# A change to a kernel

A Trainium2 kernel in raw Bass. Each change is traced through the code before it is run; then its result is given, and at the end why.

## The inputs

From the reference program:

~~~python
D_MODEL = 1024
BATCH = 1
SEQ = 256
DEPTH = 2
N_MIXERS = 2
N_A_LAYERS = (DEPTH + 1) // 2
N_B_LAYERS = DEPTH // 2
RMS_EPS = 1e-6
NEG_INF = -1e30
A_GROUPS = ((128, 1), (512, 4), (2048, 16))
A_N_GROUPS = len(A_GROUPS)
A_HEADS = 16
A_HEAD_DIM = D_MODEL // A_HEADS
A_WIDTH = A_HEADS * A_HEAD_DIM
A_IN_WIDTH = A_N_GROUPS * 3 * A_WIDTH
ROPE_THETA = 10000.0
B_HEADS = 4
B_KEY_DIM = D_MODEL // 2 // B_HEADS
B_VAL_DIM = D_MODEL // B_HEADS
B_QK_WIDTH = B_HEADS * B_KEY_DIM
B_V_WIDTH = B_HEADS * B_VAL_DIM
B_GATE_RANK = 16
B_GATE_TAU = 16.0
B_CHUNK = 64
B_IN_WIDTH = 2 * B_QK_WIDTH + 2 * B_V_WIDTH + 2 * B_GATE_RANK
FFN_HIDDEN = -(-8 * D_MODEL // (3 * 256)) * 256
DEPTH_2 = 1
CTX_LEN = 256
GRID_W = 64
ATTN_HEADS = 8
ATTN_KV_HEADS = 2
ATTN_GROUP = ATTN_HEADS // ATTN_KV_HEADS
HEAD_DIM = 128
ROPE_AXIS_DIM = HEAD_DIM // 2
Q_BLOCK = 128
GDN_HEADS = 8
GDN_DK = 128
GDN_DV = 128
GDN_CHUNK = 64
SHORT_CONV = 3
D_FF = 2816
FFN_CONV = 3
NORM_EPS = 1e-6
def setup_inputs(seed=0):
    out = dict(first_inputs(seed))
    for name, value in second_inputs(seed + 1).items():
        if name != "x":
            out[name + "_2"] = value
    return out
def setup_inputs(seed=0):
    import zlib
    import numpy as np
    out = dict(_drawn_inputs(seed))
    spreads = {}
    factors = {'a_q_norm': 8.0,
     'a_k_norm': 8.0,
     'b_gate_bias_f': 3.76,
     'b_gate_bias_b': 3.673,
     'b_out_norm': 15.504,
     'ctx_2': 19.087,
     'c_ctx_2': 10.196,
     'b_mod_2': 4.142,
     'q_norm_w_2': 200.0,
     'k_norm_w_2': 200.0,
     'a_log_2': 3.342,
     'gdn_norm_w_2': 41.039,
     'ffn_conv_b_2': 34.761}
    for name, (base, spread) in spreads.items():
        noise = np.random.default_rng([zlib.crc32(name.encode()), seed]).standard_normal(out[name].shape)
        drawn = base * np.exp(spread * noise) if base else spread * noise
        out[name] = jnp.asarray(drawn.astype(out[name].dtype))
    for name, factor in factors.items():
        out[name] = (out[name] * factor).astype(out[name].dtype)
    return out
~~~

## The kernel

This version passes the check below. Parts that the changes do not touch are left out, as marked.

~~~python
from contextlib import contextmanager
import concourse.bass as bass
from concourse import mybir
import numpy as np
F32 = mybir.dt.float32
F32R = mybir.dt.float32r
I32 = mybir.dt.int32
ALU = mybir.AluOpType
ACT = mybir.ActivationFunctionType
AX = mybir.AxisListType
P = 128
D = 1024
KT = D // P
# ... lines 14 to 16 left out
CW = 512
# ... lines 18 to 24 left out
CHUNK = 64
NCH = SEQ // CHUNK
FF = 2816
FT = FF // P
N_FFC = FF // 256
# ... lines 30 to 60 left out
    both = []
# ... lines 62 to 84 left out
        self.sem, self.by, self.n, self.counts = nc.alloc_semaphore("s_" + name), by, 0, newest
    def inc(self, ins):
        ins.then_inc(self.sem, 1)
        self.n += 1
        if self.counts:
            Signal.newest[self.by] = (self.sem, self.n)
# ... lines 91 to 136 left out
        i_ = act.activation(self.whi[:, h % NHI, k, :], self.raw[:, h % NRAW, k, :], ACT.Copy)
# ... lines 138 to 165 left out
def build(nc, ins, out, const_at, vec_at, row_at):
# ... lines 167 to 180 left out
    ps = nc.alloc_psum_tensor("ps", [P, 8, 512], F32)
# ... lines 182 to 185 left out
    grow = place("grow", [P, 2, D])
    gcol = place("gcol", [P, 2, KT])
# ... lines 188 to 209 left out
    class Carve:
        def __init__(self, start=0, end=arena_n, of=None, lead=0):
            self.at, self.end, self.lead = start, end + lead, lead
            self.of, self.zero = (wide, XS) if of is None else (of, 0)
        def __call__(self, *shape):
            n = int(np.prod(shape))
            at = self.zero + self.at + (GAP - self.lead if self.zero and self.at >= 0 else 0)
            v = self.of[:, at:at + n]
            self.at += n
            assert self.at <= self.end, (self.at, self.end)
            names = "abcdef"[:len(shape)]
            if len(shape) > 1:
                v = v.rearrange(f"p ({' '.join(names)}) -> p {' '.join(names)}", **dict(zip(names, shape)))
            return v
# ... lines 224 to 232 left out
    ident = const("ident")
# ... lines 234 to 270 left out
    def chunk_feat(chunk, banks, both=False, blocks=range(4), keep=False, stage=None, seq=0, between=None):
# ... lines 272 to 294 left out
    def chunk_pairs(chunk, bank, x, between=None):
# ... lines 296 to 309 left out
    class Split:
# ... lines 311 to 326 left out
        def on_pe(self, groups=range(KT // 2)):
            for g in groups:
                for j in range(2):
                    for t in range(TT):
                        i_ = pe.transpose(ps[:, self.banks[g], (j * 2 + t) * P:(j * 2 + t + 1) * P], self.src(t, 2 * g + j), ident)
                xs_tr.inc(i_)
# ... lines 333 to 342 left out
        def on_act(self, groups=range(KT // 2)):
            for g in groups:
                hs = self.half(0, g)
                if self.shift is not None:
                    act.wait_ge(xs_mod.sem, self.mod0 + g + 1)
                    i_ = act.activation(hs, self.staged(g), ACT.Copy)
                else:
                    act.wait_ge(xs_tr.sem, self.tr0 + g + 1)
                    if self.scale is None and self.perm is None:
                        i_ = act.activation(hs, self.view(g), ACT.Copy)
                    else:
                        for k in range(2):
                            by = 1.0 if self.scale is None else self.scale[:, 2 * g + k:2 * g + k + 1]
                            i_ = act.activation(self.put(hs[:, k]), self.seen(self.view(g)[:, k]), ACT.Copy, scale=by)
                xs_hi.inc(i_)
        def on_dve(self, groups=range(KT // 2)):
            if self.shift is not None:
                for g in groups:
                    dve.wait_ge(xs_tr.sem, self.tr0 + g + 1)
                    for k in range(2):
                        kk = 2 * g + k
                        i_ = dve.tensor_scalar(self.staged(g)[:, k], self.view(g)[:, k], self.scale[:, kk:kk + 1],
                                               self.shift[:, kk:kk + 1], ALU.mult, ALU.add)
                    xs_mod.inc(i_)
            for g in groups:
                hs, ls = self.half(0, g), self.half(1, g)
                dve.wait_ge(xs_hi.sem, self.hi0 + g + 1)
                if self.shift is not None:
                    i_ = dve.tensor_tensor(ls, self.staged(g), hs.bitcast(F32), ALU.subtract)
                elif self.scale is None and self.perm is None:
                    i_ = dve.tensor_tensor(ls, self.view(g), hs.bitcast(F32), ALU.subtract)
                else:
                    for k in range(2):
                        if self.scale is None:
                            i_ = dve.tensor_tensor(self.put(ls[:, k]), self.seen(self.view(g)[:, k]), self.put(hs[:, k].bitcast(F32)),
                                                   ALU.subtract)
                        else:
                            i_ = dve.scalar_tensor_tensor(self.put(ls[:, k]), self.seen(self.view(g)[:, k]), self.scale[:, 2 * g + k:2 * g + k + 1],
                                                          self.put(hs[:, k].bitcast(F32)), ALU.mult, ALU.subtract)
                xs_lo.inc(i_)
    nw_raw = Signal(nc, "dma", "narrow_in")
    x_in = [rows_in, nw_raw]
    def first_norm(scale, chunk):
# ... lines 386 to 392 left out
        def on_act():
            act.wait_ge(vs.sem, vs.n)
            act.activation(small[:, 5:6], eps_col, ACT.Sqrt)
            for t in range(TT):
                act.wait_ge(x_in[t].sem, 16)
                as_.inc(act.activation(sq, resid[:, t, :], ACT.Square, scale=D ** -0.5, accum_out=st[:, t:t + 1]))
                act.wait_ge(as_.sem, as_.n)
                st_rt.inc(act.activation(st[:, t:t + 1], st[:, t:t + 1], ACT.Sqrt, bias=eps_col))
            W.hi(chunk[0])
            act.wait_ge(first_in.sem, first_in.n)
            split.on_act()
            W.hi(chunk[1])
        def on_dve():
            for t in range(TT):
                dve.wait_ge(st_rt.sem, rt0 + t + 1)
                vs.inc(dve.reciprocal(st[:, t:t + 1], st[:, t:t + 1]))
                dve.wait_ge(vs.sem, vs.n)
                dve.wait_ge(x_in[t].sem, 16)
                st_ready.inc(dve.tensor_scalar(xn[:, t, :], resid[:, t, :], st[:, t:t + 1], None, ALU.mult))
            W.lo(chunk[0])
            dve.wait_ge(first_in.sem, first_in.n)
            split.on_dve()
            W.lo(chunk[1])
        def on_pe():
            pe.wait_ge(first_in.sem, first_in.n)
            for _ in range(8):
                pe.matmul(ps[:, 0, 0:P], ident, ident, start=True, stop=True)
            for t in range(TT):
                pe.wait_ge(st_ready.sem, sc0 + t + 1)
                split.tile_on_pe(t)
            for _ in range(16):
                pe.matmul(ps[:, 0, 0:P], ident, ident, start=True, stop=True)
        return load, on_act, on_dve, on_pe
    tile_ok = Signal(nc, "pe", "last_tile")
    added = Signal(nc, "dve", "tile_added")
    def last_tok(chunk, banks, seq, behind=None):
        for t, b in enumerate(banks):
            for s, half in enumerate(chunk):
# ... lines 431 to 433 left out
                for k in range(HK):
                    kk, t0 = s * HK + k, t * P
                    i_ = mm3(ps[:, b, :], xh(kk, t0, t0 + P, seq), xl(kk, t0, t0 + P, seq), wh[:, k, :], wl[:, k, :], kk == 0, kk == KT - 1)
# ... lines 437 to 447 left out
    class Norm:
        def __init__(self, start, scale, shift=None, perm=None, bank=0, to=None):
            c = Carve(start=start)
            self.bank, self.to = bank, to
# ... lines 452 to 454 left out
        def on_act(self, t, at):
            act.wait_ge(added.sem, at)
            as_.inc(act.activation(self.sq, resid[:, t, :], ACT.Square, scale=D ** -0.5, accum_out=self.st[:, t:t + 1]))
            act.wait_ge(as_.sem, as_.n)
            st_rt.inc(act.activation(self.st[:, t:t + 1], self.st[:, t:t + 1], ACT.Sqrt, bias=eps_col))
            self.root[t] = st_rt.n
        def on_dve(self, t):
            dve.wait_ge(st_rt.sem, self.root[t])
            vs.inc(dve.reciprocal(self.st[:, t:t + 1], self.st[:, t:t + 1]))
            dve.wait_ge(vs.sem, vs.n)
            st_ready.inc(dve.tensor_scalar(self.xn[:, t, :], resid[:, t, :], self.st[:, t:t + 1], None, ALU.mult))
            self.ready[t] = st_ready.n
        def split(self, last, ahead=None):
            parts = Split(lambda t, k: self.xn[:, t, k * P:(k + 1) * P], 0, self.stage, self.scale, self.shift, self.perm, self.bank, to=self.to)
# ... lines 469 to 471 left out
            for t in range(TT):
                pe.wait_ge(st_ready.sem, self.ready[t])
                parts.tile_on_pe(t)
                if ahead is None:
                    keep_warm((self.bank + 4) % 8, (2, 2 if self.shift is None else 4)[t])
            W.hi(last)
            parts.on_act()
            if ahead is not None:
                ahead(1)
                W.lo(last)
                parts.on_dve()
            else:
                parts.on_dve()
                W.lo(last)
    class Deferred:
        def __init__(self, start, scale, to, r, rb, hi0):
            c = Carve(start=start)
# ... lines 489 to 494 left out
        def group_pe(self, g, tiles):
            for t in tiles:
                for j in range(2):
                    i_ = pe.transpose(ps[:, 4 + g % 2, (j * 2 + t) * P:(j * 2 + t + 1) * P], resid[:, t, (2 * g + j) * P:(2 * g + j + 1) * P], ident)
# ... lines 499 to 515 left out
        def rows_pe(self):
            pe.wait_ge(st_ready.sem, self.ready)
            for t in range(TT):
                i_ = pe.matmul(ps[:, 6, t * P:(t + 1) * P], self.r[:, t:t + 1].to_broadcast([P, P]), ident, start=True, stop=True)
            tile_ok.inc(i_)
            self.rows_at = tile_ok.n
        def on_act(self, nxt):
            assert xs_hi.n == self.hi0
            self.parts.on_act((0, 1))
            W.hi(nxt[1])
            self.parts.on_act((2, 3))
            W.hi(nxt[2])
            for t in range(TT):
                act.wait_ge(added.sem, self.at + t + 2)
                as_.inc(act.activation(self.sq, resid[:, t, :], ACT.Square, scale=D ** -0.5, accum_out=self.r[:, t:t + 1]))
                act.wait_ge(as_.sem, as_.n)
            st_rt.inc(act.activation(self.r, self.r, ACT.Sqrt, bias=eps_col))
            self.root = st_rt.n
        def on_dve(self, nxt):
            W.lo(nxt[1])
            self.parts.on_dve((2, 3))
            W.lo(nxt[2])
            dve.wait_ge(st_rt.sem, self.root)
            st_ready.inc(dve.reciprocal(self.r, self.r))
            self.ready = st_ready.n
# ... lines 541 to 544 left out
    def first_rows(chunk, bank, t, seq, rows):
# ... lines 546 to 549 left out
        for k in rows:
            i_ = mm3(ps[:, bank, :], xh(k, t * P, (t + 1) * P, seq), xl(k, t * P, (t + 1) * P, seq), wh[:, k, :], wl[:, k, :], k == 0, False)
        return i_
    def second_rows(chunk, bank, t, seq, rows):
# ... lines 554 to 556 left out
        for k in rows:
            mm3(ps[:, bank, :], xh(HK + k, t * P, (t + 1) * P, seq), xl(HK + k, t * P, (t + 1) * P, seq), wh[:, k, :], wl[:, k, :], False, False)
    def add_product(chunks, b0, b1, seq, nxt, norm, gate=None, tmp=None, rows=range(HK)):
        a0, deferred = added.n, isinstance(norm, Deferred)
        def on_pe():
            chunk_tok(chunks[0], (b0, b0 + 1), (2 * seq, 2 * seq + 1), (1,), rows=rows)
            last_tok(chunks[1], (b1, b1 + 1), seq, (norm.early_pe, norm.tile_0_pe) if deferred else None)
        def on_act():
            for h in (*chunks[1], nxt[0]):
                W.hi(h)
            if deferred:
                norm.on_act(nxt)
                return
            for t in range(TT):
                norm.on_act(t, a0 + t + 1)
# ... lines 572 to 604 left out
        return on_pe, on_act, on_dve
    nw_hi = Signal(nc, "act", "narrow_hi")
    nw_lo, nw_out = Signal(nc, "dve", "narrow_lo"), Signal(nc, "pe", "narrow_out")
    def narrow(srcs, raw_, halves, bank, n, m=32, seq=0):
# ... lines 609 to 613 left out
        def on_act():
            act.wait_ge(nw_raw.sem, n_in)
            nw_hi.inc(act.activation(halves[:, 0], raw_, ACT.Copy))
        def on_dve():
            dve.wait_ge(nw_raw.sem, n_in)
            dve.wait_ge(nw_hi.sem, lo_at)
            nw_lo.inc(dve.tensor_tensor(halves[:, 1], raw_, halves[:, 0].bitcast(F32), ALU.subtract))
        def on_pe():
            pe.wait_ge(nw_lo.sem, lo_at)
            wait_xs(0)
            wait_xs(1)
            for k in range(KT):
                if n == SEQ:
                    rh, rl = xs[:, 2 * seq, k, :], xs[:, 2 * seq + 1, k, :]
                else:
                    rh, rl = xs[:, 0:4:2, k, :], xs[:, 1:4:2, k, :]
                i_ = mm3(ps[0:m, bank, 0:n], halves[:, 0, k, :], halves[:, 1, k, :], rh, rl, k == 0, k == KT - 1)
            nw_out.inc(i_)
        return on_load, on_act, on_dve, on_pe, out_at
    ff_y0, ff_act, ff_hi = (Signal(nc, "act", "ffn_" + n) for n in ("mid", "act", "hi"))
    ff_y, ff_val, ff_lo = (Signal(nc, "dve", "ffn_" + n) for n in ("conv", "val", "lo"))
    DOWN = ((0, (HK, HK)), (8, (HK, HK)), (16, (HK, 2)))
    def ffn(up, down, nxt, norm, conv=None, gate=None, beside=None, at_=None, ahead=None, mod=None, x=xf, pre=None):
        c = Carve(end=HID)
        tmp, val = c(2, 2, SEQ), c(2, 2, SEQ)
        yb = c(2, 4, SEQ) if conv is not None else None
# ... lines 640 to 647 left out
        def tap(ci, q, t):
            return conv[:, q // 2, t, ci * 2 + q % 2:ci * 2 + q % 2 + 1]
        def on_pe():
            for ci in range(N_FFC):
                if ci >= 2:
                    pe.wait_ge(ff_val.sem, v0 + ci - 1)
                if mod is not None:
                    mod.on_pe(ci)
                chunk_pairs(up[ci], 2 * (ci % 2), x, {(0, 0): pre.tile_1_pe, (1, 1): pre.rows_pe} if pre is not None and ci == 0 else None)
            for n in range(2):
                if n and beside is not None:
                    beside.on_pe(1)
                for j, (k0, nks) in enumerate(DOWN):
                    if n and j == 2:
                        break
                    if n == 0:
                        pe.wait_ge(ff_lo.sem, l0 + min(k0 // 2 + HK, N_FFC))
                    if mod is not None and (n or j):
                        mod.on_pe(N_FFC + 3 * n + j)
                    for s, half in enumerate(down[n][j]):
# ... lines 668 to 671 left out
                        if (n, j, s) == (0, 0, 0) and (beside is not None or mod is not None):
                            pe.wait_ge(ff_val.sem, v0 + N_FFC)
                            if beside is not None:
                                beside.on_pe(0)
                            if mod is not None:
                                mod.on_pe(N_FFC)
            if mod is not None:
                mod.on_pe(N_FFC + 5, last=True)
# ... lines 680 to 697 left out
        def on_act():
            at_.meet(act)
            for ci in range(N_FFC):
                par, g0 = ci % 2, 2 * (ci % 2)
                blocks = ps[:, g0:g0 + 2, :].rearrange("p b (q n) -> p (b q) n", q=2)
                if conv is None or ci == 0:
# ... lines 704 to 712 left out
                elif conv is None:
                    ff_act.inc(act.activation(tmp[:, par, :, :], blocks[:, 0:2], ACT.Silu))
                else:
# ... lines 716 to 718 left out
                    if ci + 1 < N_FFC:
# ... lines 720 to 722 left out
                    if ci + 1 < N_FFC:
                        W.hi(order[ci + 1][1])
                act.wait_ge(ff_val.sem, v0 + ci + 1)
                ff_hi.inc(act.activation(hid[:, 0, ci * 2:ci * 2 + 2, :], val[:, par, :, :], ACT.Copy))
            for i, chunk in enumerate(order[N_FFC:]):
                if i in (1, 4) and beside is not None:
                    beside.on_act(i // 4)
# ... lines 730 to 736 left out
        def on_dve():
            at_.meet(dve)
            for ci in range(N_FFC):
                par, g0 = ci % 2, 2 * (ci % 2)
                blocks = ps[:, g0:g0 + 2, :].rearrange("p b (q n) -> p (b q) n", q=2)
                if conv is None or ci == 0:
# ... lines 743 to 752 left out
                if conv is not None:
# ... lines 754 to 763 left out
                    if ci + 1 < N_FFC:
# ... lines 765 to 771 left out
                if conv is not None and ci + 1 < N_FFC:
# ... lines 773 to 777 left out
                if mod is not None:
                    mod.on_dve(ci)
            rest = order[N_FFC:]
            for n in range(2):
                for i, chunk in enumerate((rest[:3], rest[3:])[n]):
                    if i == 1 and beside is not None:
                        beside.on_dve(n)
                    for h in chunk:
                        W.lo(h)
                    if mod is not None:
                        mod.on_dve(N_FFC + 3 * n + i, last=n == 1 and i == 2)
# ... lines 789 to 821 left out
        on_pe()
        on_act()
        on_dve()
        if not deferred:
            norm.split(*nxt[1:], **({} if ahead is None else {"ahead": ahead}))
    md_sil = Signal(nc, "act", "mod_silu", False)
    md_in = [Signal(nc, "dma", f"mod_in{i}") for i in range(2)]
# ... lines 829 to 835 stand in the diff
        md_sil.inc(act.activation(sil[:, 1, :], vcol("c_ctx"), ACT.Silu))
    class Modulation:
        def __init__(self, chunks, shares, lat, ctx):
            slots = len(shares)
            self.chunks, self.at_, self.slots = chunks, Stage(), slots
            self.half = mod_half
            self.sums, self.bank = [lat, ctx], {}
            self.sil = small[:, 8:8 + 2 * KT].rearrange("p (q k) -> p q k", q=2)
            passes = [(j, s, q) for j in chunks for s in range(2) for q in range(2 if j < MOD_BOTH else 1)]
            cut = [-(-len(passes) * sum(shares[:i]) // sum(shares)) for i in range(slots + 1)]
            self.turns = [passes[a:b] for a, b in zip(cut, cut[1:])]
            ends = {j: max(i for i, t in enumerate(self.turns) for x in t if x[0] == j) for j in chunks}
            self.ends = [[j for j in chunks if ends[j] == i] for i in range(slots)]
            dve.wait_ge(md_sil.sem, 1)
# ... lines 850 to 855 stand in the diff
                for s in range(2):
                    h = 2 * j + s
                    if h - 2 >= 2 * self.chunks[0]:
                        pool.wait_ge(md_read.sem, h - 1)
                    md_in[s].inc_dma(pool.dma_start(self.half[:, s], w_mod[s * HK * P:(s + 1) * HK * P, j * CW:(j + 1) * CW].rearrange("(k p) n -> p k n", p=P)))
        def on_dve(self, i, last=False):
            for j in self.done(i - 2, last):
                self.out(j)
            for j, s, q in self.turns[i] if i < self.slots else ():
                a = self.sums[q][:, j % 2]
                dve.wait_ge(md_in[s].sem, 16 * (j + 1))
                if s == 0 and j >= self.chunks[0] + 2:
                    dve.wait_ge(md_cols.sem, j - 1)
                if s:
                    dve.wait_ge(md_read.sem, 2 * j + 1)
                for k in range(HK):
                    by = self.sil[:, q, s * HK + k:s * HK + k + 1]
                    if s or k:
                        dve.wait_ge(vs.sem, vs.n)
                        i_ = dve.scalar_tensor_tensor(a, self.half[:, s, k], by, a, ALU.mult, ALU.add)
                    else:
                        i_ = dve.tensor_scalar(a, self.half[:, s, k], by, None, ALU.mult)
                    if k < HK - 1:
                        vs.inc(i_)
                if q == (1 if j < MOD_BOTH else 0):
                    md_read.inc(i_)
# ... lines 882 to 892 stand in the diff
                                       const("pick")[:, 15 - q:17 - q], start=q == 0, stop=q == (1 if j < MOD_BOTH else 0))
                md_cols.inc(i_)
        def out(self, j):
            which, k4 = j // 2, slice(4 * (j % 2), 4 * (j % 2) + 4)
            bias = vcol("b_mod")[:, which * KT + 4 * (j % 2):which * KT + 4 * (j % 2) + 4]
            src = ps[:, self.bank[j], 0:8].rearrange("p (k s) -> p k s", s=2)
            dve.wait_ge(md_cols.sem, j + 1)
            if which % 3 == 2:
                md_out.inc(dve.tensor_tensor(gcol[:, which // 3, k4], src[:, :, 0], bias, ALU.add))
            else:
                v_ = (0, 1, None, 2, 3)[which]
                md_out.inc(dve.scalar_tensor_tensor(modcol[:, v_, k4, :], src, 1.0 if v_ % 2 else 0.0, bc(bias, 2, 2), ALU.add, ALU.add))
# ... lines 905 to 907 left out
    class HeadNorm:
# ... lines 909 to 929 left out
        def on_act(self, u, x):
            self.squares(u, x)
            self.root(u)
# ... lines 933 to 958 left out
        def on_dve(self, u, x, sin):
            self.sums(u)
            self.scale_and_sin(u, x, sin)
# ... lines 962 to 979 left out
    def layer_a(chunks, out_chunks, nxt, norm):
        c = Carve(lead=16)
# ... lines 982 to 988 left out
        c = Carve(-256, 0)
        r1, r2 = c(16), c(16)
        c = Carve(-XS // 2, 0)
        qz = [c(6, P) for _ in range(3)]
        kT = [c(6, P) for _ in range(2)]
        c = Carve(-XS // 2, 0)
# ... lines 995 to 1003 left out
        use, evac = [], []
# ... lines 1005 to 1031 left out
        def on_pe():
# ... lines 1033 to 1037 left out
            def piece(j, t, s):
# ... lines 1039 to 1045 left out
                for k in range(HK):
                    kk = s * HK + k
                    i_ = mm3(ps[:, bank_of(j, t), :], xh(kk, t * P, (t + 1) * P), xl(kk, t * P, (t + 1) * P),
                             wh[:, k, :], wl[:, k, :], kk == 0, kk == KT - 1)
                if t:
                    W.used.inc(i_)
            def transposed(p, i):
# ... lines 1053 to 1060 left out
                for j in range(4):
                    n = 4 * i + j
                    i_ = pe.transpose(ps[:, 4, j * P:(j + 1) * P], q_k[:, n // 6, n % 6 // 2, n % 2, p * P:(p + 1) * P], ident)
# ... lines 1064 to 1079 left out
            def transposes(u):
# ... lines 1081 to 1083 left out
                for j in range(4):
                    i_ = pe.transpose(ps[:, 2, j * P:(j + 1) * P], E[:, u % 2, j * P:(j + 1) * P], ident)
# ... lines 1086 to 1101 left out
            for u in range(N_U):
# ... lines 1103 to 1121 left out
                if u in turn_at:
# ... lines 1123 to 1126 left out
                    split.on_pe((g,))
# ... lines 1128 to 1136 left out
            split.on_pe((3,))
# ... lines 1138 to 1140 left out
        def on_act():
# ... lines 1142 to 1144 left out
            def values_out(j):
                g, kind, half = A_ORDER[j]
                to = vv[:, g, :, half * CW:(half + 1) * CW]
                if half:
                    for t in range(TT):
                        i_ = act.activation(to[:, t], x_of(j)[t], ACT.Copy)
                else:
                    i_ = act.activation(to, x_of(j), ACT.Copy)
# ... lines 1153 to 1162 left out
            def right(p):
                act.wait_ge(aa_tp.sem, 3 * p + 3)
                aa_k.inc(act.activation(kT[p % 2][:, 2:6, :], ps[:, 4, :].rearrange("p (a b) -> p a b", b=P), ACT.Copy))
# ... lines 1166 to 1177 left out
            for u in range(N_U):
# ... lines 1179 to 1198 left out
                aa_et2.inc(act.activation(ET, ps[:, 2, :], ACT.Copy))
# ... lines 1200 to 1271 left out
        def on_pool():
            at_.meet(pool)
            pool.wait_ge(rows_in.sem, rows_at)
            for j in range(2):
                for g in range(NG):
                    for t in range(TT):
                        pool.tensor_tensor(tabs[:, 0, g, j, t, :], cosv[:, t, :], gains[:, j, g, :], ALU.mult)
                        for s_ in range(2):
                            o_, i_ = slice(s_ * 32, s_ * 32 + 32), slice(32 - s_ * 32, 64 - s_ * 32)
                            last = pool.tensor_tensor(tabs[:, 1, g, j, t, o_], sinv[:, t, o_], gains[:, j, g, i_], ALU.mult)
            gs.inc(last)
# ... lines 1283 to 1286 left out
        on_pe()
# ... lines 1288 to 1298 left out
    class GateWeights:
        def __init__(self):
            w_in = ins["b_w_in"][0]
            c = Carve(start=B_EARLY + 2 * KT * 2 * GLA_RANK)
            wz = c(KT, 2 * GLA_RANK)
# ... lines 1304 to 1314 left out
        def on_pe(self, n):
            pass
        def on_act(self, n):
            if n == 0:
                self.hi()
        def on_dve(self, n):
            if n == 0:
                self.lo()
    def layer_b(chunks, out_chunks, nxt_chunk, norm, gw, pre):
        c = Carve()
# ... lines 1325 to 1342 left out
        last = [b4[:, 0, :, CHUNK - 1], b4[:, 1, :, 0]]
        r_sq, r_dv = small[:, 0:2], small[:, 2:4]
        def project_pe():
            pe.wait_ge(md_out.sem, MOD_A)
# ... lines 1347 to 1366 left out
        def project_act():
# ... lines 1368 to 1371 left out
            lb_evac.inc(act.activation(qT, ps[:, 0:4, 0:SEQ], ACT.Copy, scale=GLA_DK ** -0.5))
# ... lines 1373 to 1379 left out
            lb_evac.inc(act.activation(kT_, ps[:, 0:4, 0:SEQ], ACT.Copy))
            act.wait_ge(as_.sem, as_.n)
            lb_ln.inc(act.activation(t2, t2, ACT.Ln, bias=1.0))
            for j in range(4):
# ... lines 1384 to 1391 left out
                for t in range(TT):
                    i_ = act.activation(o_[:, t], ps[:, (4 + 2 * j) % 8 + t, :], ACT.Copy if j < 2 else ACT.Silu,
                                        scale=(r_sq if j < 2 else pre.r)[:, t:t + 1])
                lb_evac.inc(i_)
                if j == 1:
                    W.hi(later[4][0])
                    act.wait_ge(lb_e3.sem, 1)
                    for d in range(2):
                        act.activation(dec[:, d, :], last[d], ACT.Exp)
# ... lines 1401 to 1412 left out
        def project_dve():
# ... lines 1414 to 1453 left out
            for d in range(2):
                i_ = dve.tensor_tensor(e34[:, d], bc(last[d], 2, CHUNK), b4[:, d], ALU.subtract)
# ... lines 1456 to 1466 left out
        def left_pe(h):
            qd, kd, ke = qd_[h % 3], kd_[h % 2], ke_[h % 2]
            pe.wait_ge(lb_qk.sem, h + 1)
            for d in range(2):
                for t in range(TT):
                    i_ = pe.transpose(ps[:, 0, (2 * d + t) * P:(2 * d + t + 1) * P], ke[:, d, t * P:(t + 1) * P], ident)
# ... lines 1473 to 1480 left out
        def right_act(h):
# ... lines 1482 to 1486 left out
            for q in range(2):
                rr = slice(64 * q, 64 * q + 64)
                i_ = act.activation(kt[q][rr].rearrange("p a b c -> p (a b c)"), ps[rr, 0, :], ACT.Copy)
# ... lines 1490 to 1503 left out
        c = Carve(-XS // 2, 0)
        S = c(2, NCH, GLA_DV)
# ... lines 1506 to 1513 left out
        def heads_pe():
            for h in range(GLA_HEADS):
# ... lines 1516 to 1543 left out
                if h:
# ... lines 1545 to 1547 left out
                    split.on_pe((h - 1,))
# ... lines 1549 to 1552 left out
            split.on_pe((GLA_HEADS - 1,))
# ... lines 1554 to 1615 left out
            prod_dve()
        heads_pe()
        heads_act()
        heads_dve()
# ... lines 1620 to 1625 stand in the diff
            self.ctx, self.st, self.sq, self.xn, stage = ctx, c(8), c(D), c(TT, D), c(4, 512)
            kept = list(xs_want)
            self.split = Split(lambda t, k: self.xn[:, t, k * P:(k + 1) * P], 1, stage, modcol[:, 1, :, 1], modcol[:, 0, :, 1], bank=0)
            xs_want[:] = kept
# ... lines 1630 to 1641 stand in the diff
                self.split.on_pe()
        def on_act(self, n):
# ... lines 1644 to 1651 stand in the diff
                act.wait_ge(as_.sem, as_.n)
            st_rt.inc(act.activation(self.st[:, 0:TT], self.st[:, 0:TT], ACT.Sqrt, bias=eps_col))
        def on_dve(self, n):
            if n:
                self.split.on_dve()
                return
            dve.wait_ge(st_rt.sem, self.rt0 + 1)
            vs.inc(dve.reciprocal(self.st[:, 0:TT], self.st[:, 0:TT]))
            dve.wait_ge(vs.sem, vs.n)
            for t in range(TT):
                i_ = dve.tensor_scalar(self.xn[:, t, :], self.ctx[:, t, :], self.st[:, t:t + 1], None, ALU.mult)
            st_ready.inc(i_)
# ... lines 1664 to 1675 left out
    def attention_2(chunks, nxt, after, o, raw0):
        c = Carve(end=arena_n - 2048 - 4 * SEQ)
# ... lines 1678 to 1730 left out
        def on_pe():
# ... lines 1732 to 1737 left out
            for g in range(KV2):
                for t in range(NT2):
                    i_ = pe.transpose(ps[:, g, t * P:(t + 1) * P], k[:, t, g * HD2:(g + 1) * HD2], ident)
# ... lines 1741 to 1769 left out
        def q_transposes(g):
# ... lines 1771 to 1773 left out
            for t in range(TT):
                for h in range(GROUP2):
                    i_ = pe.transpose(ps[:, 4 * (1 - g) + t, h * P:(h + 1) * P], q[:, t, g * CW + h * P:g * CW + (h + 1) * P], ident)
# ... lines 1777 to 1784 left out
        def transposes(u):
# ... lines 1786 to 1789 left out
            for j in range(NT2):
                i_ = pe.transpose(ps[:, 4 + par, j * P:(j + 1) * P], E[:, par, j * P:(j + 1) * P], ident)
# ... lines 1792 to 1803 left out
        def on_act():
# ... lines 1805 to 1812 left out
            c2_v.inc(act.activation(v, ps[:, 0:4, 256:512], ACT.Copy))
# ... lines 1814 to 1824 left out
            for u in range(16):
                if u < 15:
                    exponentials(u + 1)
                if u == 2:
                    W.wait_used(act, nxt[1])
                    as_.inc(act.activation(raw0.rearrange("p (b h) n -> p b (h n)", b=2), ps[:, 0:2, :], ACT.Copy))
# ... lines 1831 to 1833 left out
                c2_etv.inc(act.activation(ET[:, u % 2, :], ps[:, 4 + u % 2, :], ACT.Copy))
# ... lines 1835 to 1890 left out
        on_pe()
# ... lines 1892 to 1895 left out
    gi_z, gi_conv, gi_zf, gi_zl = (Signal(nc, "dve", "gdn_" + n) for n in ("conv_left", "conv", "gates", "lengths"))
# ... lines 1897 to 1899 left out
    gs_ss, gs_rows, gs_ends, gs_x, gs_sc = (Signal(nc, "dve", "gdn_" + n) for n in ("len_sums", "log_rows", "ends", "left", "columns"))
    def gdn_scalars(G, cols_, c, zf, zl, t1, t2):
# ... lines 1902 to 1909 left out
        def on_pe():
            pe.wait_ge(gi_conv.sem, 5)
            for t in range(NT2):
                i_ = pe.transpose(ps[:, 0, 16 * t:16 * t + 16], zl[0:16, t * P:(t + 1) * P], ident[0:16, 0:16])
            gs_len.inc(i_)
            pe.wait_ge(gs_beta.sem, 1)
            pe.wait_ge(gs_rows.sem, 1)
            for t in range(NT2):
                i_ = pe.transpose(ps[:, 1, t * P:(t + 1) * P], G[:, t * P:(t + 1) * P], ident)
            gs_cols.inc(i_)
            pe.wait_ge(gs_ends.sem, 1)
            gs_gl.inc(pe.matmul(ps[:, 2, 0:64], ones[0:64, :], E[0:64].rearrange("p d h t -> p (d h t)"), start=True, stop=True))
            keep_warm(3, 4)
# ... lines 1923 to 1938 left out
        def dve_1():
# ... lines 1940 to 1955 left out
            for d in range(2):
                r = slice(32 * d, 32 * d + 32)
                ends = G[r, P - 1::P] if d == 0 else G[r, 0::P]
                i_ = dve.tensor_tensor(E[r, d], bc(ends, 1, GDN_HEADS), bc(ident[r, 32 * d:32 * d + GDN_HEADS], 2, NT2), ALU.mult)
# ... lines 1960 to 1986 left out
        return on_pe, act_1, act_2, dve_1, dve_2, dve_3
    def gdn_inputs(chunks, qkv, G, cols_, raw0):
        c = Carve(start=24 * 512, end=GATES)
# ... lines 1990 to 1992 left out
        wz = wz_.rearrange("p (k n) -> p k n", k=KT)
# ... lines 1994 to 2011 left out
        def on_pe():
            for ci in range(1, 6):
                if ci >= 2:
                    pe.wait_ge(gi_conv.sem, ci - 1)
                if ci == 5:
                    pe.wait_ge(gi_zf.sem, 1)
                    pe.wait_ge(gi_zl.sem, 1)
                if ci < 5:
                    chunk_feat(chunks[ci], range(4 * (ci % 2), 4 * (ci % 2) + 4), both=ci >= 2, stage=at_ if ci == 1 else None)
                if ci == 4:
                    pe.wait_ge(gi_conv.sem, 4)
                    nar_pe()
                    for g in range(8):
                        pe.wait_ge(gi_sq.sem, g + 1)
                        w = CW if g < 4 else SEQ
                        for j in range(2):
                            n = 2 * pairs[g] + j
                            i_ = pe.matmul(ps[0:16, 7, 0:w], pick[:, 15 - n:31 - n], sq[:, g % 2, j, 0:w], start=(n == 8), stop=(n == 7))
                        gi_len.inc(i_)
            gi_len.inc(chunk_feat(chunks[5], (4, 5), True, (0, 1), keep=True))
            chunk_feat(chunks[5], (6, 7), True, (2, 3))
            sc_pe()
        def on_act():
            at_.meet(act)
            for i, (ci, qs) in enumerate(pieces):
# ... lines 2037 to 2061 left out
                for q in qs:
                    i_ = act.activation(y[:, q, 0:n], banks_of(ci)[:, q], ACT.Copy, scale=tap(ci, q, 1))
# ... lines 2064 to 2112 left out
    def gdn_heads(qkv, G, cols_, masks, o, K, XN, XT, PT, t0, prep, rec, ring, ahead):
# ... lines 2114 to 2154 left out
        def on_pe():
# ... lines 2156 to 2296 left out
        done = [a.rearrange("p h t n -> p (h t n)") for a in (K[0], XN[0])]
        Rl, D1l, D2l = ([done[j // 2][:, (j % 2) * 1024 + q * CW:(j % 2) * 1024 + (q + 1) * CW] for q in range(2)] for j in range(3))
        def on_act():
# ... lines 2300 to 2324 left out
            def recurrence(kind, n):
# ... lines 2326 to 2334 left out
                elif kind == "xr":
# ... lines 2336 to 2340 left out
                    for j, d, h, ph, t, T in chain(n):
                        i_ = act.activation(slot(D2, j), slot(ps[:, 7, :], j), ACT.Copy, scale=dk[:, d, h, T:T + 1])
                    gr_d.inc(i_)
            def levels(ph):
                L0 = N_LS * ph
                for s in range(N_LS + 2):
                    if s < N_LS:
# ... lines 2348 to 2350 left out
                        gl_ue.inc(act.activation(U[:, s % 2], ps[:, s % 2, :], ACT.Copy))
                    if 0 <= s - 1 < N_LS:
# ... lines 2353 to 2356 left out
                        gl_ye.inc(act.activation(Y[:, q % 2], ps[:, 2 + q % 2, :], ACT.Copy))
                    if ph and s in steps:
                        recurrence(*steps[s])
            def outputs():
                for s in range(8):
# ... lines 2362 to 2366 left out
                    for j, d, h, ph, t, T in chain(8 + s):
                        i_ = act.activation(slot(D1l[s % 2], j), slot(ps[:, 2 + s % 2, :], j), ACT.Copy, scale=dd[:, d, h, T:T + 1])
                        if s < 4:
                            i_ = act.activation(slot(D2l[s % 2], j), slot(ps[:, 2 + s % 2, :], j), ACT.Copy, scale=dk[:, d, h, T:T + 1])
                    gr_d.inc(i_)
                    q = s - 1
                    if 0 <= q < 4:
                        act.wait_ge(gr_o.sem, q + 1)
                        for j, d, h, ph, t, T in chain(8 + q):
                            i_ = act.activation(o[:, T, h * P:(h + 1) * P], slot(ps[:, 6 + q % 2, :], j), ACT.Copy, scale=rq[:, h, T:T + 1])
# ... lines 2377 to 2390 left out
        def on_dve():
# ... lines 2392 to 2433 left out
            def first(Gn):
                ph, hs, Ts, off = gi(Gn)
                dve.wait_ge(gp_m1.sem, Gn + 1)
                gp_x.inc(dve.tensor_tensor(XT[ph][:, hs], m4(ident), XT[ph][:, hs], ALU.subtract))
# ... lines 2438 to 2560 left out
        on_pe()
# ... lines 2562 to 2566 left out
    def layer_c(akv, z_chunks, pa, pd, outs, qkv_chunks, nxt, norm):
        attn = Carve(start=arena_n - 2048)(TT, D)
        raw0 = Carve(start=arena_n - 2048 - 4 * SEQ)(4, SEQ)
        attention_2(akv, qkv_chunks[0], qkv_chunks[1], attn, raw0)
        c = Carve()
# ... lines 2572 to 2575 left out
        def slots(raw_=None, hi=None):
            at = (first_z + raw_) % NRAW if hi is None else NRAW + (first_z + hi) % NHI
            return Carve(at * HALF, (at + 1) * HALF, spare)
        K, PT = ([KP[j], slots(2 + j)(GDN_HEADS, TT, P)][::1 - 2 * j] for j in range(2))
        XN = [c(GDN_HEADS, TT, P), slots(hi=2)(GDN_HEADS, TT, P)]
        cols_ = [c(2, GDN_HEADS, NT2) for _ in range(6)] + [c(GDN_HEADS, NT2), c(GDN_HEADS, TT)]
        G = c(CW)
        gdn_inputs(qkv_chunks, qkv, G, cols_, raw0)
        to_x = Carve(-XS // 2, 0)
# ... lines 2585 to 2590 left out
        c = Carve()
# ... lines 2592 to 2614 left out
        prod_pe, prod_act, prod_dve = add_product(outs, 4, 6, 1, nxt, norm, grow[:, 0, :], z[:, :, 0:CW])
        prod = sq.rearrange("p (t n) -> p t n", t=TT)
        def gates_pe():
            xs_want[:] = [0, 0]
            for j in range(6):
# ... lines 2620 to 2623 left out
                if j == 5:
                    pe.wait_ge(c3_ev.sem, 4)
                    pe.wait_ge(c3_o.sem, 1)
                    split_g.on_pe()
                chunk_tok(z_chunks[j], (2 * (j % 4), 2 * (j % 4) + 1))
            pe.wait_ge(xs_lo.sem, lo_g)
            split_a.on_pe()
            xs_want[:] = want_g
            for j in range(4):
# ... lines 2633 to 2637 left out
                if j == 3:
                    chunk_tok(four[j], (6, 7), (0, 1), (0,))
                    pe.wait_ge(c3_o.sem, 2)
                    split_y.on_pe((0, 1))
# ... lines 2642 to 2647 left out
            split_y.on_pe((2, 3))
# ... lines 2649 to 2720 left out
    def weights():
        add = W.add
        a_in, a_out, b_in, b_out = ins["a_w_in"][0], ins["a_w_out"][0], ins["b_w_in"][0], ins["b_w_out"][0]
        w_in = ins["w_in_2"][0]
        def ffn_chunks(up, down):
            ups = [add(gate_up(up, c_)) for c_ in range(N_FFC)]
# ... lines 2727 to 2740 left out
        n["ffn_c"] = ffn_chunks(ins["w_up_2"][0], ins["w_down_2"][0])
        return n
    assert const_at["ident"] == (0, P)
# ... lines 2744 to 2746 left out
    a_norm = vcol("attn_norm").rearrange("p (l k) -> p l k", k=KT)
    f_norm = vcol("ffn_norm").rearrange("p (l k) -> p l k", k=KT)
    N = weights()
    x_load, x_act, x_dve, x_pe = first_norm(a_norm[:, 0, :], N["a_in"][0])
# ... lines 2751 to 2759 left out
    for e in (pe, act, dve, pool):
        e.wait_ge(consts_in.sem, consts_in.n)
    silu_columns()
    to_a = Deferred(4096, f_norm[:, 0, :], xg, small[:, 0:2], Carve(start=4608)(SEQ), xs_hi.n + 4)
# ... lines 2764 to 2770 stand in the diff
                   lambda hi0: Deferred(0, f_norm[:, 1, :], xg, small[:, 0:2], Carve(start=8704)(SEQ), hi0), gw, to_b)
    ctx = Carve(start=HID - TT * D)(TT, D)
# ... lines 2773 to 2779 stand in the diff
    layer_c(N["akv"], N["z"], N["pa"], N["pd"], N["out"], N["qkv"], N["ffn_c"][0][0],
            Norm(24 * CW + 64, modcol[:, 3, :, 0], modcol[:, 2, :, 0], to=xf))
    conv = vcol("ffn_conv").rearrange("p (a t n) -> p a t n", a=2, t=4)
    class FinalNorm:
        def __init__(self):
            c = Carve(start=7168)
# ... lines 2786 to 2789 left out
        def on_act(self, t, at):
            act.wait_ge(added.sem, at)
            as_.inc(act.activation(self.sq, resid[:, t, :], ACT.Square, scale=D ** -0.5, accum_out=self.st[:, t:t + 1]))
            act.wait_ge(as_.sem, as_.n)
            st_rt.inc(act.activation(self.st[:, t:t + 1], self.st[:, t:t + 1], ACT.Sqrt, bias=eps_col))
            self.root[t] = st_rt.n
        def on_dve(self, t):
            dve.wait_ge(st_rt.sem, self.root[t])
            vs.inc(dve.reciprocal(self.st[:, t:t + 1], self.st[:, t:t + 1]))
            dve.wait_ge(vs.sem, vs.n)
            dve.wait_ge(rows_in.sem, self.rows_at)
            final.inc(dve.scalar_tensor_tensor(self.o[:, t, :], resid[:, t, :], self.st[:, t:t + 1], self.gain, ALU.mult, ALU.mult))
        def split(self):
            pass
    final = Signal(nc, "dve", "result")
# ... lines 2805 to 2811 stand in the diff
                W.hold[h].meet(sp)
            W.load(h)
        for t in range(TT):
            sp.wait_ge(final.sem, t + 1)
            stored.inc_dma(sp.dma_start(out[0, t * P:(t + 1) * P, :], last_norm.o[:, t, :]))
# ... lines 2817 to 2830 left out
def kernel(**inputs):
# ... lines 2832 to 2835 left out
    conv = np.concatenate([g["ffn_conv_w_2"][0], g["ffn_conv_b_2"]], 0)
    conv = conv.reshape(4, 2, FT, P).transpose(3, 1, 0, 2).reshape(P, -1)
# ... lines 2838 to 2842 left out
    vecs, vec_at = pack([
# ... lines 2844 to 2846 left out
        ("ffn_conv", conv), ("gdn_conv", gdn_conv), ("gdn_rows", gdn_rows), ("b_mod", by_partition(g["b_mod_2"]))])
# ... lines 2848 to 2852 left out
    arrays.update(consts=consts, vecs=vecs, rows=rows, a_mask=attention_masks(), gdn_masks=inverse_masks())
# ... lines 2854 to 2859 left out
~~~

## The check

Each version is built for the chip and then run in the instruction-level simulator with its race detector on. The run must end, and the outputs must be finite and agree with the reference within bounds. A version can fail by a data race, a semaphore race, a deadlock, NaN or inf, wrong values, a read of memory that it has not written, or a refusal by the build. The simulator fills memory that was never written with NaN and refuses most reads of bytes that still belong to an earlier tile.

## Change 1, to the kernel above

~~~diff
--- before.py
+++ after.py
@@ -829,7 +829,7 @@
     md_read, md_out = (Signal(nc, "dve", "mod_" + n) for n in ("read", "out"))
     md_cols = Signal(nc, "pe", "mod_cols")
     w_mod = ins["w_mod_2"][0]
-    MOD_BOTH, MOD_A = 4, 7
+    MOD_BOTH, MOD_A = 4, 6
     def silu_columns():
         sil = small[:, 8:8 + 2 * KT].rearrange("p (q k) -> p q k", q=2)
         act.activation(sil[:, 0, :], vcol("c"), ACT.Silu)
@@ -850,6 +850,9 @@
             self.load()
         def done(self, i, last):
             return [j for e in (self.ends[i:] if last else self.ends[i:i + 1] if i >= 0 else ()) for j in e]
+        def late(self, i, last):
+            gone = [j for e in self.ends[:N_FFC - 3] for j in e] if i == N_FFC else [j for e in self.ends[:i - 2] for j in e]
+            return [j for e in (self.ends if last else self.ends[:i - 1]) for j in e if j not in gone]
         def load(self):
             self.at_.meet(pool)
             for j in self.chunks:
@@ -882,11 +885,11 @@
                 else:
                     vs.inc(i_)
         def on_pe(self, i, last=False):
-            for j in self.done(i - 3, last):
+            for j in self.done(i - 3, last) if i < N_FFC else self.late(i, last):
                 pe.wait_ge(md_read.sem, 2 * j + 2)
                 if j:
                     pe.wait_ge(md_out.sem, j)
-                self.bank[j] = 7 if i < N_FFC else 0
+                self.bank[j] = 7 if i < N_FFC else 0 if j < MOD_A else 3
                 for b in range(4):
                     for q in range(2 if j < MOD_BOTH else 1):
                         i_ = pe.matmul(ps[:, self.bank[j], 2 * b:2 * b + 2], self.sums[q][:, j % 2, b * P:(b + 1) * P],
@@ -1620,6 +1623,25 @@
         heads_pool()
         return norm
     mg_bc, mg_out = Signal(nc, "pe", "mod_gates_spread"), Signal(nc, "act", "mod_gates_out")
+    def gate_row_pe(g):
+        pe.wait_ge(md_out.sem, (MOD_A, 12)[g])
+        for k in range(KT):
+            i_ = pe.matmul(ps[:, 2 * g + k // 4, (k % 4) * P:(k % 4 + 1) * P], gcol[:, g, k:k + 1].to_broadcast([P, P]),
+                           ident, start=True, stop=True)
+        mg_bc.inc(i_)
+    def gate_row_act(g):
+        act.wait_ge(mg_bc.sem, g + 1)
+        mg_out.inc(act.activation(grow[:, g, :], ps[:, 2 * g:2 * g + 2, :].rearrange("p b n -> p (b n)"), ACT.Copy))
+    class LastGate:
+        def on_pe(self, n):
+            if n == 0:
+                gate_row_pe(1)
+        def on_act(self, n):
+            if n == 0:
+                gate_row_act(1)
+        def on_dve(self, n):
+            if n == 0:
+                dve.wait_ge(mg_out.sem, 2)
     class ContextNorm:
         def __init__(self, ctx):
             c = Carve(start=2 * 2 * 2 * SEQ + TT * CW)
@@ -1630,12 +1652,7 @@
             self.rt0, self.sc0 = st_rt.n, st_ready.n
         def on_pe(self, n):
             if n == 0:
-                pe.wait_ge(md_out.sem, 12)
-                for g in range(2):
-                    for k in range(KT):
-                        i_ = pe.matmul(ps[:, 2 * g + k // 4, (k % 4) * P:(k % 4 + 1) * P], gcol[:, g, k:k + 1].to_broadcast([P, P]),
-                                       ident, start=True, stop=True)
-                mg_bc.inc(i_)
+                gate_row_pe(0)
             else:
                 pe.wait_ge(mg_out.sem, 1)
                 pe.wait_ge(st_ready.sem, self.sc0 + 1)
@@ -1644,8 +1661,7 @@
             if n:
                 self.split.on_act()
                 return
-            act.wait_ge(mg_bc.sem, 1)
-            mg_out.inc(act.activation(grow.rearrange("p g d -> p (g d)"), ps[:, 0:4, :].rearrange("p b n -> p (b n)"), ACT.Copy))
+            gate_row_act(0)
             act.wait_ge(first_in.sem, first_in.n)
             for t in range(TT):
                 as_.inc(act.activation(self.sq, self.ctx[:, t, :], ACT.Square, scale=D ** -0.5, accum_out=self.st[:, t:t + 1]))
@@ -2764,7 +2780,7 @@
     layer_a(N["a_in"], N["a_out"], (*N["ffn_a"][0][0], N["ffn_a"][0][1][0]), to_a)
     ffn_stage = Stage()
     gw = GateWeights()
-    mod = Modulation(range(MOD_A), [4] * N_FFC + [5] * 4, Carve(start=6152)(2, CW), Carve(start=5120)(2, CW))
+    mod = Modulation(range(MOD_A), [0] + [1] * (N_FFC - 1) + [2] * 5, Carve(start=6152)(2, CW), Carve(start=5120)(2, CW))
     to_b = Deferred(3072, a_norm[:, 1, :], xs[:, 2:4], small[:, 6:8], Carve(start=4864)(SEQ), xs_hi.n)
     ffn(*N["ffn_a"], (*N["b_in"][0], N["b_in"][1][0]), to_b, beside=gw, at_=ffn_stage, mod=mod, x=xg, pre=to_a)
     to_f = layer_b(N["b_in"], N["b_out"], (*N["ffn_b"][0][0], N["ffn_b"][0][1][0]),
@@ -2773,7 +2789,7 @@
     ctx_stage = Stage()
     ctx_stage.meet(act)
     first_in.inc_dma(act.dma_start(ctx, ins["ctx_2"][0].rearrange("(t p) d -> p t d", p=P)))
-    mod = Modulation(range(MOD_A, 12), [1] * 8, Carve(start=3072)(2, CW), None)
+    mod = Modulation(range(MOD_A, 12), [0] + [1] * 8 + [2, 2], Carve(start=8960)(2, CW), None)
     cn = ContextNorm(ctx)
     ffn(*N["ffn_b"], N["akv"][0], Norm(3072, modcol[:, 1, :, 0], modcol[:, 0, :, 0], bank=4), beside=cn,
         ahead=lambda s: context_first(N["akv"][0], cn.split, s), mod=mod, x=xg, pre=to_f)
@@ -2805,7 +2821,7 @@
     last_norm, last_stage = FinalNorm(), Stage()
     last_stage.meet(act)
     last_norm.load()
-    ffn(*N["ffn_c"], (), last_norm, conv, grow[:, 1, :])
+    ffn(*N["ffn_c"], (), last_norm, conv, grow[:, 1, :], beside=LastGate())
     def on_sync():
         for h in range(len(W.src)):
             if h in W.hold:
~~~

### Trace

1. Hunks in order.
- `MOD_A` goes 7 to 6: `project_pe`'s wait on `md_out`, the chunk ranges, the bank choice.
- `late`: new list of chunks for the PE at i >= `N_FFC` (11).
- `on_pe`: uses `late`; bank 7, else 0 for j < 6, else 3.
- `gate_row_pe`, `gate_row_act`, `LastGate`: banks 2g and 2g+1, `grow[:, g]`, `mg_bc`, `mg_out`.
- `ContextNorm`: only gate 0.
- First `Modulation`: chunks 0..5, 16 slots.
- Second: chunks 6..11, 11 slots, sums moved from 3072 to 8960.
- Last `ffn`: `beside=LastGate()`.

2. First Modulation. Passes: 4 chunks of 4, 2 of 2, total 20; the shares also sum to 20, so the cuts are 0,0,1,...,10,12,14,16,18,20. Ends: j0 slot 4, j1 slot 8, j2 slot 11, j3 slot 13, j4 slot 14, j5 slot 15. DVE `done(i - 2)` gives j0 at 6, j1 at 10, j2 at 13, j3 at 15, and j4, j5 at the last call, 16.

3. PE: `done(i - 3)` gives j0 at 7. `late(11)`: gone is `ends[:8]` = {j0}, the list is `ends[:10]`, so j1. `late(12)` none, `late(13)` j2, `late(14)` none, `late(15)` j3, and 16 with `last` gives j4, j5. Each chunk appears once, in order.

4. Does a DVE `out` wait on PE work behind the DVE? At DVE 10, `dve.wait_ge(md_cols.sem, j + 1)` for j1 needs PE 11, which follows the first down half. The body using that half and `order` are left out. The replaced schedule had 22 passes over shares summing to 64: cuts 11 at i=8 and 13 at i=9 put j2's end in slot 8, so it too had DVE 10 wait on PE 11. Since that version runs, the low half of the first down half-chunk must precede DVE 10. This constrains `order`: a shift of one half makes `rest` 11 remaining down halves plus `nxt[0]`, exactly six pairs, fitting `rest[:3]`, `rest[3:]` and `split(*nxt[1:])`.

5. Remaining waits there. PE 13 needs `md_read` 6 (slot 11) and `md_out` 2 (DVE 10). PE 15 needs 8 (slot 13) and `md_out` 3 (DVE 13). PE 16 j4 needs 10 and `md_out` 4 (DVE 15); j5 needs 12 (slot 15) and `md_out` 5, from DVE 16's `out(4)`. That last one is new: DVE 16 comes after `W.lo` of the sixth pair, so three unused halves may be held while the PE stands. The ring size `NHI` is left out; `slots(hi=2)` and the three-half lead of `nxt` suggest at least three. No cycle is shown.

6. Reuse of `sums[:, j % 2]`: j3 starts in slot 12 on `md_cols` 2 (PE 11), j4 in slot 14 on 3 (PE 13), j5 in slot 15 on 4 (PE 15, also needed by the preceding `out(3)`). Closed. Bank 0 for j1..j5 follows `pe.wait_ge(ff_val.sem, v0 + N_FFC)`, and each matmul after the first waits for the previous `md_out`. `project_pe` waits 6 before reusing the banks.

7. Second Modulation: 12 passes, shares sum 12, cuts 0,0,1,...,8,10,12. Ends: j6 slot 2, j7 4, j8 6, j9 8, j10 9, j11 10. PE: j6 at 5, j7 at 7, j8 at 9. `late(11)`: gone is {j6, j7, j8}, list reaches slot 9, so j9 and j10. `late(12)`: j11. Call 16 has `gone` = `ends[:14]`, everything. DVE outs: 4, 6, 8, 10, 11, 12.

8. Waits there: PE 11 j9 needs `md_read` 20, `md_out` 9; j10 needs 22 (slot 9) and `md_out` 10, from DVE 10, which needs only j9's matmul. PE 12 j11 needs 24 (slot 10) and `md_out` 11 from DVE 11. DVE 11 needs the first pair's halves, with nothing behind PE 12. No cycle. DMA counts: chunk 6 waits 16*7 after six earlier increments per half; h = 12 and 13 rely on `at_.meet(pool)`. The counts agree.

9. Bank 3 is the new target. Do the odd up chunks still hold it? Chunk 9 used banks 2 and 3, and `ff_val` reaching 11 precedes it. `gate_row_pe(0)` uses banks 0 and 1, so ACT's read of those touches another bank. The Trainium skill's PSUM page makes the bank and quadrant the unit of collision; these banks differ.

10. Does `ContextNorm`'s split (banks 0 to 3) overwrite bank 3 while DVE reads j11? `cn.on_pe(1)` waits `mg_out` 1 and `st_ready`, and `st_ready` is raised before `mod.on_dve(12)`, so these do not order it. By step 4's pairing, the third pair of `rest` holds the second half of the third down chunk. Its `W.lo` follows `mod.on_dve(12)`, and the PE must consume it before n = 1. The skill's PSUM page gives VectorE a strict FIFO queue; that alone is issue order, but the DVE also passes later dependent low-half work before the PE is released. The left-out `W` lines carry this order, so a residue remains.

11. Gate values: `which` 2 is j4, j5, so `md_out` 6 covers `gcol[:, 0]`; `which` 5 is j10, j11, so 12 covers `gcol[:, 1]`. `(MOD_A, 12)[g]` is right. `modcol` columns for the context come from j0..j3, all with both sums; `None` is never indexed for j >= 6. The contiguous view of two banks read by ACT has 1024 columns, matching `grow[:, g, :]`.

12. `LastGate` in the last `ffn`: the PE call now sits behind `ff_val` 11, so banks 2 and 3 are drained. ACT waits `mg_bc` 2 at i = 1, after its first pair; DVE waits `mg_out` 2 at n = 0, i = 1, after `W.lo` of its first pair. The PE needs only the first half for `gate_row_pe(1)`. There is no cycle, and `grow[:, 1]` is written before DVE's later additions. `gcol` and `grow` are separate placements, so they survive `layer_c`.

13. Sums at 8960..9984 (2*512 words). `ContextNorm` spans 3072 + 8 + 1024 + 2048 + 2048 = 8200; the old 3072 would have collided with work now overlapping, so the move is needed. The row buffer of `to_f` ends at 8704 + 256 = 8960, exactly adjacent. `ctx` starts at `HID - 2048`; `HID` is left out, so clearance needs `HID` >= 12032. The empty slot 0 delays the first write, and `at_.meet(dve)` precedes it. No printed line shows an overlap.

14. Weighing: the lists, counts and banks agree, and no certain fault appears. The riskiest new access is j11's write and read of bank 3 beside the context split, closed by the low-half wait for the third down chunk; then the room below `ctx` and the weight ring at PE 16. The forecast is a pass, with a race as the most likely alternative.

Verdict before the run: it passes the check (chance of passing: 73 in 100).

### Result

The version failed with a data race.

~~~text
PsumBankConflict: PSUM bank conflict (core 0): PE WRITE(ps) and the earlier DVE READ(ps) both use PSUM bank 3, partitions 0-31, and nothing orders them: the earlier instruction is DVE instruction #767 and engine PE is only synchronized with DVE instructions through #766.
Prior Instruction I-8483 : DVE TensorTensor wait:S[s_mod_cols]>=12 out=[dt.float32@gcol_54_set+12:[[16, 128], [1, 4]]] in=[dt.float32@ps_set+1536:[[4096, 128], [2, 4]], dt.float32@vec_51_set+350:[[354, 128], [1, 4]]] op=AluOpType.add  update:S[s_mod_out]++1
Current Instruction I-7840 :  PE Matmult out=[dt.float32@ps_set+1536:[[4096, 128], [1, 128]]] in=[dt.float32@cst_50_set:[[2335, 128], [1, 128]], dt.float32@wide_66_set+13192:[[31864, 128], [1, 128]]] start_tensor_calc=True stop_tensor_calc=True is_transpose=True tile_size=(128, 128) tile_position=(0, 0) 
~~~

## Trying a fix

Step 10 found this. The PE's transposes of `ContextNorm`'s `split` into `ps` bank 3 (+1536) are unordered after DVE #767, `out(11)`, which raises `md_out` to 12. The removed `md_out` wait had covered `cn.on_pe(1)`; `mg_out` and `st_ready` do not. Only that branch needs it again.

~~~diff
--- before.py
+++ after.py
@@ -1656,4 +1656,5 @@
             else:
                 pe.wait_ge(mg_out.sem, 1)
+                pe.wait_ge(md_out.sem, 12)
                 pe.wait_ge(st_ready.sem, self.sc0 + 1)
                 self.split.on_pe()
~~~

`md_out` 12 is raised after the last read of bank 3, so every transpose behind the wait is ordered. The DVE reaches `out(11)` at call 12, which needs only PE call 12, already behind the PE when `beside.on_pe(1)` runs at n = 1; no cycle appears. No count or space changes. A second fault could lie later, in `LastGate` or the moved sums, whose surroundings are partly left out, but their printed waits and extents look closed. Chance of passing: 85 in 100.

The patched version passed the check.

The run confirms that the added wait orders the split behind `out(11)`, and that no second fault or deadlock hid behind it; the patched version was not run on a chip. The patch cures the fault and keeps the whole change. The forecast's "needs only PE call 12" is too narrow: DVE call 12 also follows `beside.on_dve(0)`, which waits for `st_rt`, and the `W.lo` calls of two pairs. What those `W.lo` calls wait for is not printed, so that the added wait closes no cycle rests on the run and not on the printed lines alone.

## Why change 1 failed

The Trainium skill's PSUM page gives the rule: a TensorE write and a VectorE read of one bank and quadrant together raise `PSUM_COLLISION` and spoil the read. An early transpose would also replace the gate columns. A chip would be harmed whenever the two meet (not run). Before the change, chunk 11 used bank 7: its last pass fell in slot 7, so the PE took it at i = 10, below `N_FFC`.

The trace in hindsight. Step 10 found the exact pair, and saw that `mg_out` and `st_ready` leave it open, then closed it with "the third pair of `rest` holds the second half of the third down chunk". That rested on step 4's shift of one half, which was fitted and not derived.

The printed calls point to a lead of three halves: `(*N["ffn_b"][0][0], N["ffn_b"][0][1][0])` is handed to `layer_b`, and `Deferred.on_dve` converts `nxt[1]` and `nxt[2]` before the ffn starts. With two or three down halves ready before `rest` (`order` is not printed), the sixth falls in the pair at i = 1, ahead of `out(11)`, so nothing later is needed before `beside.on_pe(1)`.

The message speaks against the pairing too: a third-pair `W.lo` comes after #767, yet the PE knew only #766. Step 14's closing line falls with it. Asking which wait in `on_pe(1)` needs `md_out` 12 would have shown that there was none; the patched version supplies it.

To carry over. When a change weakens or removes a wait, or moves a PSUM result to another bank, find for each later access to that bank by another engine a wait, or a chain of waits, that cannot be met before the last reader has finished. The reader's own increment will do, and so will one ordered after it; an order of weight halves that is only inferred does not serve.
